# Differential attention: softmax weights left unnormalised by the first map's sum, with the epsilon of the head norm rescaled to match

A Trainium2 kernel in raw Bass, reviewed for correctness before it was run.

## The reference

~~~python
import math
import jax
import jax.numpy as jnp
from jax import lax
import numpy as np
D_MODEL = 1024
BATCH = 1
SEQ = 512
DEPTH = 2
GRID_W = 64
CTX_LEN = 256
N_MIXERS = 4
N_MOD = 9
EPS = 1e-6
ROPE_BASE = 10000.0
Q_BLOCK = 128
NEG_INF = -1e30
D_FF = 2816
POOL_WINDOWS = (2, 4, 8, 16)
POOL_GROUPS = len(POOL_WINDOWS)
POOL_G = D_MODEL // POOL_GROUPS
DIFF_HEADS = 8
DIFF_DH = D_MODEL // (2 * DIFF_HEADS)
MLA_HEADS = 16
MLA_Q_RANK = 384
MLA_KV_RANK = 256
MLA_NOPE = 64
MLA_ROPE = 32
MLA_V = D_MODEL // MLA_HEADS
NA_HEADS = 16
NA_DH = D_MODEL // NA_HEADS
NA_KH = 8
NA_KW = 16
kernel_name = 'hybrid_interleaved_dit_ctx_prefix'
def n_layers_of(m):
    return len(range(m, DEPTH, N_MIXERS))
def rms_norm(x, g):
    xf = x.astype(jnp.float32)
    y = xf * lax.rsqrt(jnp.mean(xf * xf, axis=-1, keepdims=True) + EPS)
    return y.astype(x.dtype) * g
def modulate(x, g, shift, scale):
    return rms_norm(x, g) * (1 + scale) + shift
def swiglu(h, w_in, w_out):
    gate, up = jnp.split(h @ w_in, 2, axis=-1)
    return (jax.nn.silu(gate) * up) @ w_out
def ffn_half_step(xs, md, k, g, w_in, w_out):
    h = modulate(xs, g, md[3 * k], md[3 * k + 1])
    return xs + 0.5 * md[3 * k + 2] * swiglu(h, w_in, w_out)
def axial_rope(n_tok, dim, dtype):
    nf = dim // 4
    inv = ROPE_BASE ** (-jnp.arange(nf, dtype=jnp.float32) / nf)
    t = jnp.arange(n_tok, dtype=jnp.int32)
    pos = jnp.stack([t // GRID_W, t % GRID_W], axis=-1).astype(jnp.float32)
    ang = jnp.broadcast_to(pos[:, :, None, None] * inv, (n_tok, 2, 2, nf)).reshape(n_tok, dim)
    return jnp.cos(ang).astype(dtype), jnp.sin(ang).astype(dtype)
def apply_rope(x, cos, sin):
    n, dim = cos.shape
    nf = dim // 4
    xs = x.reshape(x.shape[:-1] + (2, 2, nf))
    rot = jnp.stack([-xs[..., 1, :], xs[..., 0, :]], axis=-2).reshape(x.shape)
    bshape = (n,) + (1,) * (x.ndim - 3) + (dim,)
    return x * cos.reshape(bshape) + rot * sin.reshape(bshape)
def over_query_blocks(fn, q):
    b, s = q.shape[:2]
    nb = s // Q_BLOCK
    qb = jnp.moveaxis(q.reshape((b, nb, Q_BLOCK) + q.shape[2:]), 1, 0)
    out = lax.map(fn, qb)
    return jnp.moveaxis(out, 0, 1).reshape((b, s) + out.shape[3:])
def softmax_attend(q, k, v, scale):
    s = jnp.einsum('bqhd,bkhd->bhqk', q, k).astype(jnp.float32) * scale
    p = jax.nn.softmax(s, axis=-1).astype(v.dtype)
    return jnp.einsum('bhqk,bkhe->bqhe', p, v)
def pool_mix(h, w, b, scale):
    bsz, n, _ = h.shape
    hf = h.astype(jnp.float32).reshape(bsz, n, POOL_GROUPS, POOL_G)
    cs = jnp.concatenate([jnp.zeros_like(hf[:, :1]), jnp.cumsum(hf, axis=1)], axis=1)
    t = jnp.arange(n)[:, None]
    win = jnp.array(POOL_WINDOWS, dtype=jnp.int32)[None, :]
    lo = jnp.clip(t - win // 2, 0, n)
    hi = jnp.clip(t - win // 2 + win, 0, n)
    grp = jnp.arange(POOL_GROUPS)[None, :]
    mean = (cs[:, hi, grp] - cs[:, lo, grp]) / (hi - lo).astype(jnp.float32)[None, :, :, None]
    d = (mean - hf).astype(h.dtype)
    y = jnp.einsum('bngi,gio->bngo', d, w) + b
    return y.reshape(h.shape) * scale
def diff_project(h, w_qkv, qk_g):
    b, n, _ = h.shape
    qkv = (h @ w_qkv).reshape(b, n, 3, DIFF_HEADS, 2, DIFF_DH)
    q = rms_norm(qkv[:, :, 0], qk_g[0])
    k = rms_norm(qkv[:, :, 1], qk_g[1])
    v = qkv[:, :, 2].reshape(b, n, DIFF_HEADS, 2 * DIFF_DH)
    return q, k, v
def diff_attend(q, k, v, lam):
    s = jnp.einsum('bqhcd,bkhcd->bhcqk', q, k).astype(jnp.float32) * (DIFF_DH ** -0.5)
    p = jax.nn.softmax(s, axis=-1)
    a = (p[:, :, 0] - lam * p[:, :, 1]).astype(v.dtype)
    return jnp.einsum('bhqk,bkhe->bqhe', a, v)
def diff_mixer(hl, hc, w_qkv, qk_g, lam_p, sub_g, w_o, lam_init, want_ctx):
    ql, kl, vl = diff_project(hl, w_qkv, qk_g)
    qc, kc, vc = diff_project(hc, w_qkv, qk_g)
    cos, sin = axial_rope(hl.shape[1], DIFF_DH, hl.dtype)
    ql, kl = apply_rope(ql, cos, sin), apply_rope(kl, cos, sin)
    lp = lam_p.astype(jnp.float32)
    lam = jnp.exp(jnp.sum(lp[0] * lp[1])) - jnp.exp(jnp.sum(lp[2] * lp[3])) + lam_init
    k_all = jnp.concatenate([kl, kc], axis=1)
    v_all = jnp.concatenate([vl, vc], axis=1)
    def finish(o):
        o = rms_norm(o, sub_g) * (1.0 - lam_init)
        return o.reshape(o.shape[0], o.shape[1], D_MODEL) @ w_o
    yl = finish(over_query_blocks(lambda qb: diff_attend(qb, k_all, v_all, lam), ql))
    yc = finish(diff_attend(qc, kc, vc, lam)) if want_ctx else None
    return yl, yc
def mla_project(h, w_dq, q_g, w_uq, w_dkv, kv_g, w_ukv, qk_g):
    b, n, _ = h.shape
    q = (rms_norm(h @ w_dq, q_g) @ w_uq).reshape(b, n, MLA_HEADS, MLA_NOPE + MLA_ROPE)
    q = jnp.concatenate([rms_norm(q[..., :MLA_NOPE], qk_g[0, :MLA_NOPE]),
                         rms_norm(q[..., MLA_NOPE:], qk_g[0, MLA_NOPE:])], axis=-1)
    ckv, k_pe = jnp.split(h @ w_dkv, [MLA_KV_RANK], axis=-1)
    kv = (rms_norm(ckv, kv_g) @ w_ukv).reshape(b, n, MLA_HEADS, MLA_NOPE + MLA_V)
    k_nope = rms_norm(kv[..., :MLA_NOPE], qk_g[1, :MLA_NOPE])
    k_pe = rms_norm(k_pe, qk_g[1, MLA_NOPE:])
    return q, k_nope, k_pe, kv[..., MLA_NOPE:]
def mla_attend(q, k_nope, k_pe, v):
    s = (jnp.einsum('bqhd,bkhd->bhqk', q[..., :MLA_NOPE], k_nope)
         + jnp.einsum('bqhr,bkr->bhqk', q[..., MLA_NOPE:], k_pe)).astype(jnp.float32)
    p = jax.nn.softmax(s * ((MLA_NOPE + MLA_ROPE) ** -0.5), axis=-1).astype(v.dtype)
    return jnp.einsum('bhqk,bkhe->bqhe', p, v)
def mla_mixer(hl, hc, w_dq, q_g, w_uq, w_dkv, kv_g, w_ukv, qk_g, w_o, want_ctx):
    ql, kl_nope, kl_pe, vl = mla_project(hl, w_dq, q_g, w_uq, w_dkv, kv_g, w_ukv, qk_g)
    qc, kc_nope, kc_pe, vc = mla_project(hc, w_dq, q_g, w_uq, w_dkv, kv_g, w_ukv, qk_g)
    cos, sin = axial_rope(hl.shape[1], MLA_ROPE, hl.dtype)
    ql = jnp.concatenate([ql[..., :MLA_NOPE], apply_rope(ql[..., MLA_NOPE:], cos, sin)], axis=-1)
    kl_pe = apply_rope(kl_pe, cos, sin)
    k_nope = jnp.concatenate([kl_nope, kc_nope], axis=1)
    k_pe = jnp.concatenate([kl_pe, kc_pe], axis=1)
    v = jnp.concatenate([vl, vc], axis=1)
    b, n = hl.shape[:2]
    ol = over_query_blocks(lambda qb: mla_attend(qb, k_nope, k_pe, v), ql)
    yl = ol.reshape(b, n, MLA_HEADS * MLA_V) @ w_o
    yc = None
    if want_ctx:
        yc = mla_attend(qc, kc_nope, kc_pe, vc).reshape(b, hc.shape[1], MLA_HEADS * MLA_V) @ w_o
    return yl, yc
def na_project(h, w_qkv, qk_g):
    b, n, _ = h.shape
    qkv = (h @ w_qkv).reshape(b, n, 3, NA_HEADS, NA_DH)
    return rms_norm(qkv[:, :, 0], qk_g[0]), rms_norm(qkv[:, :, 1], qk_g[1]), qkv[:, :, 2]
def na_mixer(hl, hc, w_qkv, qk_g, rpb, w_o, want_ctx):
    ql, kl, vl = na_project(hl, w_qkv, qk_g)
    qc, kc, vc = na_project(hc, w_qkv, qk_g)
    b, n = hl.shape[:2]
    rows = n // GRID_W
    kh = min(NA_KH, rows)
    scale = NA_DH ** -0.5
    qg = ql.reshape(b, rows, GRID_W, NA_HEADS, NA_DH)
    kg = kl.reshape(b, rows, GRID_W, NA_HEADS, NA_DH)
    vg = vl.reshape(b, rows, GRID_W, NA_HEADS, NA_DH)
    col = jnp.arange(GRID_W)
    col_start = jnp.clip(col - NA_KW // 2, 0, GRID_W - NA_KW)
    col_mask = (col[None, :] >= col_start[:, None]) & (col[None, :] < col_start[:, None] + NA_KW)
    col_idx = jnp.clip(col[None, :] - col[:, None] + NA_KW - 1, 0, 2 * NA_KW - 2)
    def row_block(r):
        rs = jnp.clip(r - kh // 2, 0, rows - kh)
        q_r = lax.dynamic_index_in_dim(qg, r, axis=1, keepdims=False)
        k_r = lax.dynamic_slice_in_dim(kg, rs, kh, axis=1)
        v_r = lax.dynamic_slice_in_dim(vg, rs, kh, axis=1).reshape(b, kh * GRID_W, NA_HEADS, NA_DH)
        s_loc = jnp.einsum('bqhd,bikhd->bhqik', q_r, k_r).astype(jnp.float32) * scale
        row_idx = rs + jnp.arange(kh) - r + NA_KH - 1
        bias = rpb[:, row_idx[None, :, None], col_idx[:, None, :]]
        s_loc = jnp.where(col_mask[:, None, :], s_loc + bias.astype(jnp.float32), NEG_INF)
        s_loc = s_loc.reshape(b, NA_HEADS, GRID_W, kh * GRID_W)
        s_ctx = jnp.einsum('bqhd,bkhd->bhqk', q_r, kc).astype(jnp.float32) * scale
        p = jax.nn.softmax(jnp.concatenate([s_loc, s_ctx], axis=-1), axis=-1).astype(vl.dtype)
        return (jnp.einsum('bhqk,bkhe->bqhe', p[..., :kh * GRID_W], v_r)
                + jnp.einsum('bhqk,bkhe->bqhe', p[..., kh * GRID_W:], vc))
    out = lax.map(row_block, jnp.arange(rows, dtype=jnp.int32))
    yl = jnp.moveaxis(out, 0, 1).reshape(b, n, D_MODEL) @ w_o
    yc = None
    if want_ctx:
        yc = softmax_attend(qc, kc, vc, scale).reshape(b, hc.shape[1], D_MODEL) @ w_o
    return yl, yc
def setup_inputs(seed: int = 0) -> dict:
    key = jax.random.key(seed)
    ks = iter(jax.random.split(key, 40))
    D = D_MODEL
    def nrm(shape, s):
        return jax.random.normal(next(ks), shape, jnp.float32) * s
    def gain(shape):
        return 1.0 + nrm(shape, 0.05)
    nA, nB, nC, nD = (n_layers_of(m) for m in range(N_MIXERS))
    return {
        'x': nrm((BATCH, SEQ, D), 1.0),
        'c': nrm((BATCH, D), 1.0),
        'ctx': nrm((BATCH, CTX_LEN, D), 1.0),
        'c_ctx': nrm((D,), 1.0),
        'ada_w': nrm((DEPTH, D, N_MOD * D), 0.5 * D ** -0.5),
        'ada_b': nrm((DEPTH, N_MOD * D), 0.02),
        'norm_g': gain((DEPTH, 3, D)),
        'ffn_w_in': nrm((DEPTH, 2, D, 2 * D_FF), D ** -0.5),
        'ffn_w_out': nrm((DEPTH, 2, D_FF, D), D_FF ** -0.5),
        'pool_w': nrm((nA, POOL_GROUPS, POOL_G, POOL_G), POOL_G ** -0.5),
        'pool_b': nrm((nA, POOL_GROUPS, POOL_G), 0.02),
        'pool_scale': gain((nA, D)),
        'diff_w_qkv': nrm((nB, D, 3 * D), D ** -0.5),
        'diff_qk_g': gain((nB, 2, DIFF_DH)),
        'diff_lambda': nrm((nB, 4, DIFF_DH), 0.1),
        'diff_sub_g': gain((nB, 2 * DIFF_DH)),
        'diff_w_o': nrm((nB, D, D), D ** -0.5),
        'mla_w_dq': nrm((nC, D, MLA_Q_RANK), D ** -0.5),
        'mla_q_g': gain((nC, MLA_Q_RANK)),
        'mla_w_uq': nrm((nC, MLA_Q_RANK, MLA_HEADS * (MLA_NOPE + MLA_ROPE)), MLA_Q_RANK ** -0.5),
        'mla_w_dkv': nrm((nC, D, MLA_KV_RANK + MLA_ROPE), D ** -0.5),
        'mla_kv_g': gain((nC, MLA_KV_RANK)),
        'mla_w_ukv': nrm((nC, MLA_KV_RANK, MLA_HEADS * (MLA_NOPE + MLA_V)), MLA_KV_RANK ** -0.5),
        'mla_qk_g': gain((nC, 2, MLA_NOPE + MLA_ROPE)),
        'mla_w_o': nrm((nC, MLA_HEADS * MLA_V, D), (MLA_HEADS * MLA_V) ** -0.5),
        'na_w_qkv': nrm((nD, D, 3 * D), D ** -0.5),
        'na_qk_g': gain((nD, 2, NA_DH)),
        'na_rpb': nrm((nD, NA_HEADS, 2 * NA_KH - 1, 2 * NA_KW - 1), 0.5),
        'na_w_o': nrm((nD, D, D), D ** -0.5),
    }
def reference(x, c, ctx, c_ctx, ada_w, ada_b, norm_g, ffn_w_in, ffn_w_out,
              pool_w, pool_b, pool_scale,
              diff_w_qkv, diff_qk_g, diff_lambda, diff_sub_g, diff_w_o,
              mla_w_dq, mla_q_g, mla_w_uq, mla_w_dkv, mla_kv_g, mla_w_ukv, mla_qk_g, mla_w_o,
              na_w_qkv, na_qk_g, na_rpb, na_w_o):
    xl, xc = x, ctx
    for i in range(DEPTH):
        m, j = i % N_MIXERS, i // N_MIXERS
        want_ctx = i != DEPTH - 1
        ctx_needed = want_ctx or m != 0
        mod_l = jnp.moveaxis((jax.nn.silu(c) @ ada_w[i] + ada_b[i]).reshape(-1, N_MOD, 1, D_MODEL), 1, 0)
        xl = ffn_half_step(xl, mod_l, 0, norm_g[i, 0], ffn_w_in[i, 0], ffn_w_out[i, 0])
        hl = modulate(xl, norm_g[i, 1], mod_l[3], mod_l[4])
        hc = None
        if ctx_needed:
            mod_c = (jax.nn.silu(c_ctx) @ ada_w[i] + ada_b[i]).reshape(N_MOD, 1, D_MODEL)
            xc = ffn_half_step(xc, mod_c, 0, norm_g[i, 0], ffn_w_in[i, 0], ffn_w_out[i, 0])
            hc = modulate(xc, norm_g[i, 1], mod_c[3], mod_c[4])
        if m == 0:
            yl = pool_mix(hl, pool_w[j], pool_b[j], pool_scale[j])
            yc = pool_mix(hc, pool_w[j], pool_b[j], pool_scale[j]) if want_ctx else None
        elif m == 1:
            yl, yc = diff_mixer(hl, hc, diff_w_qkv[j], diff_qk_g[j], diff_lambda[j], diff_sub_g[j],
                                diff_w_o[j], 0.8 - 0.6 * math.exp(-0.3 * i), want_ctx)
        elif m == 2:
            yl, yc = mla_mixer(hl, hc, mla_w_dq[j], mla_q_g[j], mla_w_uq[j], mla_w_dkv[j], mla_kv_g[j],
                               mla_w_ukv[j], mla_qk_g[j], mla_w_o[j], want_ctx)
        else:
            yl, yc = na_mixer(hl, hc, na_w_qkv[j], na_qk_g[j], na_rpb[j], na_w_o[j], want_ctx)
        xl = xl + mod_l[5] * yl
        xl = ffn_half_step(xl, mod_l, 2, norm_g[i, 2], ffn_w_in[i, 1], ffn_w_out[i, 1])
        if want_ctx:
            xc = xc + mod_c[5] * yc
            xc = ffn_half_step(xc, mod_c, 2, norm_g[i, 2], ffn_w_in[i, 1], ffn_w_out[i, 1])
    return xl
_drawn_inputs = setup_inputs
def setup_inputs(seed=0):
    import zlib
    import numpy as np
    out = dict(_drawn_inputs(seed))
    spreads = {}
    factors = {'pool_b': 8.0,
     'pool_scale': 3.896,
     'diff_qk_g': 7.379,
     'diff_lambda': 3.151,
     'diff_sub_g': 5.537}
    for name, (base, spread) in spreads.items():
        noise = np.random.default_rng([zlib.crc32(name.encode()), seed]).standard_normal(out[name].shape)
        drawn = base * np.exp(spread * noise) if base else spread * noise
        out[name] = jnp.asarray(drawn.astype(out[name].dtype))
    for name, factor in factors.items():
        out[name] = (out[name] * factor).astype(out[name].dtype)
    return out
~~~

## The kernel before

This version passed the check below.

Parts that the change does not touch are left out, as marked.

~~~python
from contextlib import ExitStack
import numpy as np
import concourse.bass as bass
from concourse import mybir
F32 = mybir.dt.float32
F32R = mybir.dt.float32r
BF16 = mybir.dt.bfloat16
ALU = mybir.AluOpType
ACT = mybir.ActivationFunctionType
AX = mybir.AxisListType
P = 128
D = 1024
DC = D // P
NL, NX = 512, 256
NT = NL + NX
GRID_W = 64
D_FF = 2816
FC = D_FF // P
PARTS = 2
FP = FC // PARTS
OUT_PAIRS = DC // 2
PART_PAIRS = FP + OUT_PAIRS
FFN_PAIRS = PARTS * PART_PAIRS
N_MOD = 9
MODC = N_MOD * DC
EPS = 1e-6
WINDOWS = (2, 4, 8, 16)
PAD = max(WINDOWS) // 2
HALO = PAD
BAND = P + 2 * HALO
HEADS = 8
DH = D // (2 * HEADS)
DV = 2 * DH
TT = NT // P
QT = NL // P
LAM_INIT = 0.8 - 0.6 * float(np.exp(-0.3 * 1))
BLKS = (1, 2)
BLK_WHOLE = 3
BLK_PARTS = {1: ((11, 6, 3, 0), (17, 5, 0, 3)),
             2: ((0, 6, 3, 8), (6, 6, 0, 11), (12, 5, 0, 17), (17, 5, 0, 22))}
BLK_AT = {1: PART_PAIRS, 2: 0}
BLK_PAIRS = {k: BLK_AT[k] + BLK_WHOLE + OUT_PAIRS * len(BLK_PARTS[k]) for k in BLKS}
HN = NT // 2
HK = DC // 2
Q = HK * P
PAIR_BLK = FFN_PAIRS + 1 + BLK_PAIRS[1]
PAIR_WO = PAIR_BLK + BLK_PAIRS[2]
PAIR_FFN = (0, FFN_PAIRS + 1, PAIR_BLK, PAIR_WO + OUT_PAIRS)
PAIR_POOL = FFN_PAIRS
PAIRS = PAIR_FFN[3] + FFN_PAIRS
C_ADA_B, C_NORM_G, C_POOL_S = 0, 72, 96
C_POOL_B, C_SUB_G = 96, 104
ADA_CH = 3
ADA_COLS = ADA_CH * P
ADA_N = MODC // ADA_CH
ADA_FIRST = 2 * DC // ADA_CH
GROUPS = DC // 2
GATE_FIRST = 2 * DC
ADA_L0 = ADA_N - ADA_FIRST
ADA_L1 = (7, 15, 0, 2)
ADA_COUNT = (ADA_L0 + ADA_L1[0],) + ADA_L1[1:]
ADA_BASE = tuple(sum(ADA_COUNT[:k]) for k in range(4))
ADA_COL = (0, 2 * P)
HALF_AT = {1: (0, 0), 2: (0, 1), 4: (1, 0), 5: (1, 1)}
FIRST_AT = {2: 0, 5: 1}
OTHER_AT = {3: 0, 6: 1}
LOAD_AT = {3: 1}
PARTS3 = 3
SUM_LAG = 2
# ... lines 70 to 85 left out
def build(nc, x, ctx_in, c, c_ctx, ada_w, ada_b, norm_g, w_in, w_out, pool_w, pool_b, pool_scale,
          w_qkv, qk_g, lam_p, sub_g, w_o, rope, edge, ident_in, out):
    stack = ExitStack()
    with stack:
        def sb(name, shape, dt=F32, on=stack):
            return on.enter_context(nc.sbuf_tensor(name, shape, dt))
        def sem(name):
            return stack.enter_context(nc.semaphore(name))
        xT = sb("xT", [P, DC, NT])
        late = ExitStack()
        ostage = sb("ostage", [P, QT, D], F32, late)
        late.close()
        h_hi = sb("h_hi", [P, DC, NT], F32R)
        h_lo = sb("h_lo", [P, DC, NT], F32R)
        KMAX = 12
        w_raw = sb("w_raw", [P, 2, KMAX * P])
        w_hi = sb("w_hi", [P, 2, KMAX * P], F32R)
        w_lo = sb("w_lo", [P, 2, KMAX * P], F32R)
        ident = sb("ident", [P, P])
        ones = sb("ones", [P, P])
        ones_bf = sb("ones_bf", [P, 2], BF16)
        var = sb("var", [P, 2, TT])
        rms = sb("rms", [P, TT])
        par = sb("par", [P, 2, P])
        cs = sb("cs", [P, 2 * DC])
        mod = sb("mod", [P, 2, MODC])
        amul = sb("amul", [P, 3, 2, DC])
        gate = sb("gate", [P, 3, 2, DC])
        pscl = sb("pscl", [P, 2, DC])
        pbia = sb("pbia", [P, 2, DC])
        rope_sb = sb("rope_sb", [P, QT, 2, DH])
        gqk = sb("gqk", [P, 4, DH])
        lam_sb = sb("lam_sb", [P, 4, DH])
        lam_s = sb("lam_s", [P, 4])
        nlam = sb("nlam", [P, 1])
        subg = sb("subg", [P, 1])
        eps4 = sb("eps4", [P, 4])
        nhalf = sb("nhalf", [P, TT])
        ss = sb("ss", [P, 4, 4])
        rr = sb("rr", [P, 4, 4])
        mx = sb("mx", [P, 2])
        nm = sb("nm", [P, 2, 2])
        zz = sb("zz", [P, 2, 2])
        rz = sb("rz", [P, 2])
        ovar = sb("ovar", [P, QT])
        orms = sb("orms", [P, QT])
        edge_sb = sb("edge_sb", [P, len(WINDOWS), 4, PAD])
        align = sb("align", [P, 8])
        ffn = ExitStack()
        a_hi = sb("a_hi", [P, FP, NT], F32R, ffn)
        a_lo = sb("a_lo", [P, FP, NT], F32R, ffn)
        ffn.close()
        blk = ExitStack()
        KP = BLK_PARTS[2][0][1]
        b_hi = sb("b_hi", [P, KP, NT], F32R, blk)
        b_lo = sb("b_lo", [P, KP, NT], F32R, blk)
        s_part = sb("s_part", [P, 5, HK, HN], F32R, blk)
        s_skip = sb("s_skip", [P, 2 * NT], F32, blk)
        s_last = sb("s_last", [P, HK, HN], F32R, blk)
        p_held = sb("p_held", [P, 2, HN], F32, blk)
        u_held = sb("u_held", [P, 2, HN], F32, blk)
        t_last = sb("t_last", [P, Q], F32, blk)
        wx_hi = sb("wx_hi", [P, Q], F32R, blk)
        wx_lo = sb("wx_lo", [P, Q], F32R, blk)
        blk.close()
        ahead = ExitStack()
        ahead_skip = sb("ahead_skip", [P, 2 * KP * NT + HK * HN], F32, ahead)
        next_raw = sb("next_raw", [P, 2, DC * P], F32, ahead)
        next_w_hi = sb("next_w_hi", [P, 2, DC * P], F32R, ahead)
        next_w_lo = sb("next_w_lo", [P, 2, DC * P], F32R, ahead)
        ahead.close()
        head = ExitStack()
        head_skip = sb("head_skip", [P, 2 * KP * NT], F32, head)
        head_raw = sb("head_raw", [P, DC, 3 * DV], F32, head)
        head_hi = sb("head_hi", [P, DC, 3 * DV], F32R, head)
        head_lo = sb("head_lo", [P, DC, 3 * DV], F32R, head)
        head.close()
        sums = ExitStack()
        sums_skip = sb("sums_skip", [P, 4 * NT], F32, sums)
        s4_f32 = sb("s4_f32", [P, HK, HN], F32, sums)
        sums_gap = sb("sums_gap", [P, 2 * NT], F32, sums)
        sum_f32 = sb("sum_f32", [P, 4, 2, HN], F32, sums)
        sums.close()
        setup = ExitStack()
        first_raw = sb("first_raw", [P, GROUPS, DC, 2, 2 * P], F32, setup)
# ... lines 171 to 215 left out
        HELD = BAND + 2 * HALO
# ... lines 217 to 220 left out
        pu = stack.enter_context(nc.psum_tensor("pu", [P, 4, 512], F32))
        pv = stack.enter_context(nc.psum_tensor("pv", [P, 4, 512], F32))
        def ps(ch, s):
            return pu[:, ch, 0:NL] if s == 0 else pu[:, 2 + ch, 0:NX]
        def wo_banks(ch, s):
            return pv[:, ch, 0:NL]
        SEG = (slice(0, NL), slice(NL, NT))
        HALF = (slice(0, NX), slice(NX, NL))
        class Steps:
            def __init__(self, engine, sem_, base):
                self.engine, self.sem, self.base, self.n = engine, sem_, base, 0
            def __call__(self, i):
                self.n += 1
                i.then_inc(self.sem, 1)
                self.engine.wait_ge(self.sem, self.base + self.n)
        def row_slot(t):
            return t % 2 + 2 * int(t >= QT)
        def norm_rope(engine, step, t):
            g = 0 if t < QT else 2
            v = qkv[:, t, g * DH:2 * DV].rearrange("p (g d) -> p g d", d=DH)
            step(engine.tensor_tensor(v, v, rr[:, row_slot(t), g:4].unsqueeze(2).broadcast_to((P, 4 - g, DH)), ALU.mult))
            if t >= QT:
                engine.tensor_tensor(v, v, gqk[:, g:4, :], ALU.mult).then_inc(k_ctx_ready, 1)
                return
            for w in range(2):
                c_ = qk_c[:, w * DV:(w + 1) * DV].rearrange("p (c d) -> p c d", d=DH)
                engine.tensor_tensor(c_, v[:, 2 * w:2 * w + 2, :], rope_g[:, w, t, 0:1, :].broadcast_to((P, 2, DH)), ALU.mult)
                x_ = qkv[:, t, w * DV:(w + 1) * DV].rearrange("p (c a b d) -> p c a b d", c=2, a=2, b=2)
                o_ = qk_s[:, w * DV:(w + 1) * DV].rearrange("p (c a b d) -> p c a b d", c=2, a=2, b=2)
                sn = rope_g[:, w, t, 1:2, :].rearrange("p c (a b d) -> p c a b d", a=2, b=2)
                for b in range(2):
                    last = engine.tensor_tensor(o_[:, :, :, b, :], x_[:, :, :, 1 - b, :],
                                                sn[:, :, :, b, :].broadcast_to((P, 2, 2, DH // 4)), ALU.mult)
            step(last)
            engine.tensor_tensor(qkv[:, t, 0:2 * DV], qk_c[:], qk_s[:], ALU.add).then_inc(qk_ready, 1)
        def copy_out(engine, done, run, t):
            j0, j1 = OUT_RUNS[run]
            engine.wait_ge(ot_done, QT * run + t + 1)
            src, dst = pv[:, t, 0:(j1 - j0) * P], ostage[:, t, j0 * P:j1 * P]
            i = engine.activation(dst, src, ACT.Copy) if done is not o_late[0] else engine.tensor_copy(dst, src)
            i.then_inc(done, 1)
        A_STEPS = 2 * QT + (TT - QT)
        B_STEPS = 5 * QT
        in_x = [sem(f"in_x{t}") for t in range(TT)]
        in_cond = sem("in_cond")
        in_par = sem("in_par")
        in_par2 = sem("in_par2")
        par_z = sem("par_z")
        par_t = sem("par_t")
        par_ready = sem("par_ready")
        cond_t = sem("cond_t")
        cs_ready = sem("cs_ready")
        xt_done = sem("xt_done")
        x_ready = sem("x_ready")
        first_in = [sem(f"first_in{g}") for g in range(GROUPS)]
        first_done = sem("first_done")
        first_mod = sem("first_mod")
        x_squares = sem("x_squares")
        ada_in = [sem(f"ada_in{i}") for i in range(2)]
        ada_half = [sem(f"ada_half{i}") for i in range(2)]
        ada_step = sem("ada_step")
        part_ready = sem("part_ready")
        rest_ready = sem("rest_ready")
        ada_red = sem("ada_red")
        mod_step = sem("mod_step")
        raw_ready = [sem(f"raw_ready{i}") for i in range(2)]
        hi_ready = [sem(f"hi_ready{i}") for i in range(2)]
        split_ready = [sem(f"split_ready{i}") for i in range(2)]
        unit_done = [sem(f"unit_done{i}") for i in range(2)]
        psum_used = [sem(f"psum_used{i}") for i in range(2)]
        acthi_ready = sem("acthi_ready")
        act_ready = sem("act_ready")
        sq_ready = sem("sq_ready")
        sqa_step = sem("sqa_step")
        tail_lat = sem("tail_lat")
        tail_add = sem("tail_add")
        bias_ready = [sem(f"bias_ready{i}") for i in range(2)]
        var_done = sem("var_done")
        var_part = sem("var_part")
        var_ready = sem("var_ready")
# ... lines 301 to 353 left out
        nm_ready = sem("nm_ready")
        exp_done = sem("exp_done")
        mix_step = sem("mix_step")
        a_ready = sem("a_ready")
# ... lines 358 to 364 left out
        ostat_done = sem("ostat_done")
        ovar_ready = sem("ovar_ready")
        orms_ready = sem("orms_ready")
        ors_done = sem("ors_done")
# ... lines 369 to 371 left out
        FIRST_BANK = [pu[:, 0], pu[:, 1], pv[:, 2], pv[:, 3], pu[:, 2], pu[:, 3]]
        aw = [t[:].rearrange("p a b -> p (a b)").rearrange("p (k c) -> p k c", k=DC) for t in (w_raw, w_hi, w_lo)]
        KEYS = NT // 2
        def scores(c):
            return pu[:, 2 * c:2 * c + 2, 0:KEYS]
        OUT_RUNS = ((0, DC - 4), (DC - 4, DC - 2), (DC - 2, DC))
        EARLY = (DC - 2) * P
        N_COND, N_PAR, N_PAR2 = 3, 7, 7
        TQ = (("q", 0, QT, pv[:, 2]), ("k", 0, QT, pv[:, 3]), ("k", QT, TT, pu[:, 1]))
        def u_banks(g, s):
            return ((pu[:, 0], pu[:, 1]), (pu[:, 2], pv[:, 3]))[g % 2] if s == 0 else ((pu[:, 0],), (pu[:, 2],))[g % 2]
        def y_bank(g, o, s):
            return (pu[:, 3, 0:NL], pv[:, 2, 0:NL])[o] if s == 0 else (pv[:, 3], pu[:, 1])[g % 2][:, o * NX:(o + 1) * NX]
        def u_before(g, s):
            return 2 * g if s == 0 else 8 + g
# ... lines 387 to 390 left out
        POOL_NORM = 2
        TAILS = (1, 3, 4, 5)
        WIDE = (3, 4)
# ... lines 394 to 397 left out
        def wide_bank(c, s):
            return pu[:, c, SEG[0]] if s == 0 else pv[:, 3 - c, 0:NX] if c < 2 else pu[:, c, 0:NX]
        def last_slot(t, ch, k):
            return t[:, ch, KMAX // 2 * P:(KMAX // 2 + k) * P]
# ... lines 402 to 417 left out
        def tail_bank(i, ch, s):
            return ps(ch, s) if i < 5 else pu[:, ch, HALF[s]]
        def wide_k(i):
            return BLK_PARTS[WIDE.index(i) + 1][-1][1]
        def tail_pair(i):
            return (PAIR_WO + OUT_PAIRS if i == 5 else PAIR_FFN[TAILS.index(i) + 1] - int(i == 1)  if i < 4 else PAIR_WO) - 1
        NORM_LAYER = (0, 0, 0, 1, 1, 1)
        NORM_K = (0, 1, 2, 0, 1, 2)
        NORM_N = (NT, NT, NT, NT, NT, NL)
        FFN_N = (NT, NT, NT, NL)
        FFN_NORM = (1, 3, 4)
        FFN_IN = (0, 2, 3, 5)
        GATE, UP = 0, 1
# ... lines 431 to 433 left out
        BLK_HALF = (slice(0, HN), slice(HN, NT))
# ... lines 435 to 587 left out
        def _(gp):
            nc.gpsimd.memset(pstage[:], 0.0).then_inc(par_z, 1)
            nc.gpsimd.memset(ones[:], 1.0).then_inc(const_ready, 1)
            nc.gpsimd.memset(eps4[:], EPS).then_inc(const_ready, 1)
            nc.gpsimd.memset(nhalf[:], -0.5).then_inc(const_ready, 1)
            nc.gpsimd.memset(ones_bf[:], 1.0).then_inc(const_ready, 1)
            gp.wait_ge(const_ready, 4)
            def add(i, step, r, x0, x1):
                if adds_before(i) + step:
                    gp.wait_ge(sqa_step, adds_before(i) + step)
                nc.gpsimd.tensor_tensor(sqa[:, r], x0, x1, ALU.add).then_inc(sqa_step, 1)
            def sum_chunks(i, at={}):
# ... lines 600 to 683 left out
            def out_rms(g):
                gp.wait_ge(ovar_ready, g + 1)
                nc.gpsimd.tensor_tensor(orms[:], ovar[:], nhalf[:, 0:QT], ALU.pow).then_inc(orms_ready, 1)
            def attn_pool(h, do_c):
                step = Steps(gp, qk_step, A_STEPS * h)
                for t in range(TT):
                    if t == TT - 1 and do_c:
                        out_rms(h - 2)
                    inv_rms(h, t)
                    norm_rope(nc.gpsimd, step, t)
            step = Steps(gp, qk_step, A_STEPS - (TT - QT))
            for t in range(TT):
                if 2 <= t < QT:
                    gp.wait_ge(rope_step, 2 * (t - 1))
                inv_rms(0, t)
                if t >= QT:
                    norm_rope(nc.gpsimd, step, t)
            gp.wait_ge(rope_step, 2 * QT)
            attn_pool(1, False)
# ... lines 703 to 709 left out
        def _(act):
# ... lines 711 to 859 left out
            def block_silu(g, half):
                if half == 0:
                    act.wait_ge(blk_done, 7 * g + P2 + 1)
                    act.activation(sil[:, BLK_HALF[0]], pu[:, 0, 0:HN], ACT.Silu).then_inc(blk_sil, 1)
                else:
                    act.wait_ge(blk_u, 5 * g + C21 + 1)
# ... lines 866 to 873 left out
            def block_pair_act(g, f, first, nxt, sums=False):
# ... lines 875 to 877 left out
                if not first:
                    block_silu(g - 1, 1)
                block_hold(g, 0, pu[:, 0], P1)
                if sums:
                    act.wait_ge(blk_sum, 16 * sums)
# ... lines 883 to 893 left out
                if nxt is None:
                    block_w_hi(g + 1, P2)
                block_hold(g, 1, pu[:, 2], P5)
                if nxt is None:
                    block_w_hi(g + 1, P5)
# ... lines 899 to 1006 left out
                    t0 = 2 * b + QT * s_
                    act.activation(usb[:, g % 2, t0:t0 + 2, :], bank.rearrange("p (t o) -> p t o", t=2),
                                   ACT.Copy).then_inc(u_out, 1)
            def pool_squares(g, s_):
                for ch in range(2):
                    m = 2 * g + ch
                    act.wait_ge(pt_ready, pt_before(g, s_) + ch + 1)
                    if m >= 2:
                        act.wait_ge(sqa_step, adds_before(POOL_NORM) + 6 * s_ + max(m - 2, 1))
                    act.activation(sq[:, ch, SEG[s_]], xT[:, m, SEG[s_]], ACT.Square).then_inc(sq_ready, 1)
            def project_act(h, t):
                n = TT * h + t
                act.wait_ge(qkv_done, n + 1)
                if not (isinstance(h, int) and h == 0):
                    act.wait_ge(tq_done, 3 * h)
                    act.wait_ge(v_split, h)
                at = 0 if t < QT else DV
                bank = FIRST_BANK[t] if isinstance(h, int) and h == 0 else pv[:, t % 2]
                act.activation(qkv[:, t, at:], bank[:, at:3 * DV], ACT.Copy).then_inc(qkv_out, 1)
                if isinstance(h, int) and h == 0 and t >= QT:
                    return
                square_act(h, t)
            def square_act(h, t):
                n = TT * h + t
                at = 0 if t < QT else DV
                act.wait_ge(qkv_out, n + 1)
                if not (isinstance(h, int) and h == 0 and t < 2):
                    act.wait_ge(ss_ready, n - 1)
                act.activation(qk_sq[:, t % 2, at:2 * DV], qkv[:, t, at:2 * DV], ACT.Square,
                               scale=DH ** -0.5).then_inc(qsq_ready, 1)
            def exp_act(g, i):
                n = QT * g + i
                act.wait_ge(a_ready, n + 1)
                for c in range(2):
                    act.wait_ge(nm_ready, 2 * n + c + 1)
                    act.activation(e[:, i % 2, c, :].rearrange("p (b k) -> p b k", b=2), scores(c), ACT.Exp,
                                   scale=DH ** -0.5, bias=nm[:, i % 2, c:c + 1],
                                   accum_out=zz[:, i % 2, c:c + 1]).then_inc(exp_done, 1)
            def weights_hi(g, i):
                for b in range(2):
                    act.wait_ge(ta_done, 2 * (QT * g + i) + b + 2)
                    act.activation(aT_hi[:, 3 * b:3 * b + 3, i * P:(i + 1) * P],
                                   pv[:, 2 + b, 0:3 * P].rearrange("p (k q) -> p k q", k=3), ACT.Copy).then_inc(ta_hi, 1)
            def head_w_hi(h):
                act.wait_ge(aw_ready, 48 * h)
                for b in range(2):
                    half_w_hi(b)
            def out_square(g):
                act.wait_ge(oT_ready, g + 2)
                act.wait_ge(ors_done, g + 1)
                act.activation(ob[:], oT[:, bass.ds(g, 1), :].rearrange("p o q -> p (o q)"), ACT.Square).then_inc(osq_ready, 1)
            def out_hi(g):
                act.wait_ge(on_ready, g + 3)
                act.activation(h_hi[:, g, 0:NL], oT[:, g, :], ACT.Copy).then_inc(onh_ready, 1)
            def attn_act(h, do_a, do_b, do_c):
                g = h - 1
                if do_c:
                    out_square(h - 2)
                if not do_a:
                    out_hi(2)
                for s in range(TT):
                    if do_a:
                        project_act(h, s)
                    if do_b and 1 <= s <= QT:
                        weights_hi(g, s - 1)
                    if do_b and s < QT:
                        exp_act(g, s)
                    if not do_a and s < QT - 1:
                        out_hi(s + 3)
                if do_a:
                    if not (isinstance(h, int) and h in (0, HEADS - 1)):
                        act.wait_ge(qkv_done, TT * (h + 1))
                        head_w_hi(h + 1)
                    elif h:
                        act.wait_ge(qkv_done, TT * HEADS)
# ... lines 1082 to 1088 left out
                if not do_a:
                    out_hi(HEADS - 2)
                    act.wait_ge(pv_done, HEADS)
                    act.wait_ge(ors_done, HEADS)
                    act.activation(ob[:], pu[:, 0, :], ACT.Square).then_inc(osq_ready, 1)
                if do_b:
                    act.wait_ge(pv_done, g + 1)
                    act.activation(oT[:, bass.ds(g, 1), :].rearrange("p o q -> p (o q)"), pu[:, 0, :],
                                   ACT.Copy).then_inc(oT_ready, 1)
                if do_a:
# ... lines 1099 to 1116 left out
            act.activation(cs[:], pv[:, 1, 0:2 * DC], ACT.Silu).then_inc(cs_ready, 1)
            act.sem_inc(exp_done, 4)
            act.sem_inc(oT_ready, 1)
            for t in range(TT):
# ... lines 1121 to 1123 left out
                act.activation((sq, xn)[t % 2][:].rearrange("p a b -> p (a b)")[:, 0:D], xstage[:, t, :], ACT.Square,
                               accum_out=var[:, 0, t:t + 1]).then_inc(x_squares, 1)
            for ch in range(2):
                split_hi(ch, 0, DC)
# ... lines 1128 to 1155 left out
        def _(pe):
# ... lines 1157 to 1338 left out
            def block_pe(k):
# ... lines 1340 to 1344 left out
                def product(g, p):
# ... lines 1346 to 1349 left out
                    for j in range(HK):
                        for i, (w_, x_) in enumerate(((hi, x_hi), (hi, x_lo), (lo, x_hi))):
                            last = pe.matmul(pu[:, bank_of[p], 0:HN], w_[:, j, :], x_[:, j, :], start=(not adds and j == 0 and i == 0),
                                             stop=(j == HK - 1 and i == 2), skip_group_check=True)
                    last.then_inc(blk_done, 1)
# ... lines 1355 to 1488 left out
            def score(g, i):
                for c in range(2):
                    pe.wait_ge(exp_done, 2 * (QT * g + i) + c + 3)
                    if i == 0:
                        pe.wait_ge(oT_ready, g + 1)
                        pe.wait_ge(on_ready, g + 1)
                        pe.wait_ge(tq_split, 3 * (g + 1))
                for b in range(2):
                    ks = slice(b * KEYS, (b + 1) * KEYS)
                    for n, (q_, k_) in enumerate(((qT_hi, kT_hi), (qT_hi, kT_lo), (qT_lo, kT_hi))):
                        for c in range(2):
                            d = slice(c * DH, (c + 1) * DH)
                            last = pe.matmul(pu[:, 2 * c + b, 0:KEYS], q_[d, i * P:(i + 1) * P], k_[d, ks],
                                             start=(n == 0), stop=(n == 2))
                            if b == 1 and n == 2:
# ... lines 1504 to 1511 left out
            def values(g):
                pe.wait_ge(ta_split, 2 * QT * (g + 1) + 2)
                pe.wait_ge(v_split, g + 1)
                pe.wait_ge(exp_done, 2 * QT * (g + 1) + 4)
                for k in range(TT):
                    for n, (v_, a_) in enumerate(((vs_hi, aT_hi), (vs_hi, aT_lo), (vs_lo, aT_hi))):
                        last = pe.matmul(pu[:, 0, :], v_[:, k, :], a_[:, k, :], start=(k == 0 and n == 0),
                                         stop=(k == TT - 1 and n == 2))
                last.then_inc(pv_done, 1)
# ... lines 1521 to 1530 left out
            def out_sums(g):
                pe.wait_ge(osq_ready, g + 1)
                pe.wait_ge(exp_done, 2 * QT * (h_of(g) + 1) + 4)
                for t in range(QT):
                    last = pe.matmul(pu[:, 3, t:t + 1], ob[:, t * P:(t + 1) * P], ones[:, 0:1], start=True, stop=True)
                last.then_inc(ostat_done, 1)
            def h_of(g):
                return g if isinstance(g, int) and g == HEADS - 1 else g + 1
            def out_spread(g):
                pe.wait_ge(orms_ready, g + 1)
                for t in range(QT):
                    last = pe.matmul(pu[:, 2, t * P:(t + 1) * P], orms[:, t:t + 1].broadcast_to((P, P)), ident[:],
                                     start=True, stop=True)
                last.then_inc(ors_done, 1)
            def out_chunk(j, chs=(0, 1)):
# ... lines 1546 to 1550 left out
                for ch in chs:
                    last = chunk(ch, j, DC, h_hi[:, j], h_lo[:, j], NL, wo_banks)
                    if j == HEADS - 1:
                        last.then_inc(unit_done[ch], 1)
            def attn_pe(h, do_b, do_a, do_c, ahead=0):
                g = h - 1
                for s in range(TT - 1):
# ... lines 1558 to 1569 left out
                    if not do_a and s == 0:
                        out_chunk(0)
                    if do_b and s < QT:
                        score(g, s)
                    if not do_a and s == 0:
                        out_chunk(1)
                    if do_b and 1 <= s <= QT:
                        turn_weights(g, s - 1)
                    if not do_a and 1 <= s < QT:
# ... lines 1579 to 1581 left out
                else:
                    out_chunk(QT + 1)
                    out_spread(h - 2)
                if do_b:
                    values(g)
                if do_c and do_a:
# ... lines 1588 to 1705 left out
        def _(dve):
# ... lines 1707 to 1783 left out
            def block_c21(g):
                block_u(g, sil[:, BLK_HALF[1]], P4, pu[:, 3], u_held[:, 0], U2)
                dve.tensor_tensor(prod[:, BLK_HALF[1]], u_held[:, 1], p_held[:, 1], ALU.add).then_inc(blk_u, 1)
            def block_prod(g, half):
# ... lines 1788 to 1801 left out
            def block_pair_dve(g, f, count, first, nxt, sums=False):
# ... lines 1803 to 1820 left out
                dve.wait_ge(blk_held, 2 * g + 1)
                block_u(g, u_held[:, 0], P6, pu[:, 1], p_held[:, 0], None)
                if nxt is None:
                    block_w_lo(g + 1, P6)
# ... lines 1825 to 1827 left out
                else:
                    split_lo(0, *nxt)
                block_u(g, u_held[:, 1], P7, pu[:, 3], u_held[:, 0], U2)
                if nxt is None:
                    block_w_lo(g + 1, P7)
                else:
                    split_lo(1, *nxt)
                block_u(g, prod[:, BLK_HALF[0]], P3, pu[:, 2], u_held[:, 0], U2)
                block_prod(g, 0)
            def block_sums(k, jj):
# ... lines 1838 to 2010 left out
            def norm_rms(i, s_):
                t0, t1 = tiles(i, s_)
                n = 2 * (i - 1) + s_ + 1
                dve.wait_ge(var_done, n)
                dve.tensor_scalar(var[:, 0, t0:t1], sum_cols(s_)[:, t0:t1], 1.0 / D, EPS, ALU.mult, ALU.add).then_inc(var_part, 1)
                dve.wait_ge(var_part, n)
                dve.scalar_tensor_tensor(var[:, 1, t0:t1], sum_cols(s_)[:, TT + t0:TT + t1], 1.0 / D, var[:, 0, t0:t1], ALU.mult,
# ... lines 2018 to 2114 left out
                return last
            mod_steps = [0]
            def mod_link(i):
                i.then_inc(mod_step, 1)
                mod_steps[0] += 1
                dve.wait_ge(mod_step, mod_steps[0])
            def second_mods():
                for s_ in range(2):
                    last = dve.tensor_copy(mod[:, s_, 0:ADA_CH * ADA_L1[0]], lam_sb[:, s_, 0:ADA_CH * ADA_L1[0]])
                mod_link(last)
                add_bias(1, ADA_CH * ADA_L1[0], MODC - ADA_CH * ADA_L1[3])
                mod_link(scales(1, (0, 1, 2)))
                mod_link(gates(1, (0, 1)))
            def sum_squares(h, t):
                n = TT * h + t
                g = 0 if t < QT else 2
                dve.wait_ge(qsq_ready, n + 1)
                if not (isinstance(h, int) and h == 0 and t < 2):
                    dve.wait_ge(rr_ready, n - 1)
                dve.tensor_reduce(ss[:, row_slot(t), g:4], qk_sq[:, t % 2, g * DH:2 * DV].rearrange("p (g d) -> p g d", d=DH),
                                  AX.X, ALU.add).then_inc(ss_ready, 1)
            def row_max(step, g, i):
                for c in range(2):
                    n = 2 * (QT * g + i) + c
                    dve.wait_ge(s_done, n + 1)
                    step(dve.tensor_reduce(mx[:, c:c + 1], scores(c), AX.XY, ALU.max))
                    dve.wait_ge(exp_done, n + 1)
                    dve.tensor_scalar(nm[:, i % 2, c:c + 1], mx[:, c:c + 1], -DH ** -0.5, None, ALU.mult).then_inc(nm_ready, 1)
            def weights_lo(g, i):
                for b in range(2):
                    dve.wait_ge(ta_hi, 2 * (QT * g + i) + b + 1)
                    o = (slice(None), slice(3 * b, 3 * b + 3), slice(i * P, (i + 1) * P))
                    dve.tensor_tensor(aT_lo[o], pv[:, 2 + b, 0:3 * P].rearrange("p (k q) -> p k q", k=3),
                                      aT_hi[o].bitcast(F32), ALU.subtract).then_inc(ta_split, 1)
            def combine(step, g, i):
                n = QT * g + i
                dve.wait_ge(exp_done, 2 * n + 6)
                step(dve.reciprocal(rz[:], zz[:, i % 2, :]))
                step(dve.tensor_tensor(rz[:, 1:2], rz[:, 1:2], nlam[:], ALU.mult))
                step(dve.tensor_scalar(e[:, i % 2, 1, :], e[:, i % 2, 1, :], rz[:, 1:2], None, ALU.mult))
                dve.wait_ge(ta_done, 2 * n + 1)
                dve.scalar_tensor_tensor(a[:], e[:, i % 2, 0, :], rz[:, 0:1], e[:, i % 2, 1, :], ALU.mult,
                                         ALU.add).then_inc(a_ready, 1)
                dve.wait_ge(a_ready, n + 3)
            def head_w_lo(h, b, of=aw):
                dve.wait_ge(aw_hi, 2 * h + b + 1)
                k = slice(b * DC // 2, (b + 1) * DC // 2)
                dve.tensor_tensor(of[2][:, k, :], of[0][:, k, :], of[1][:, k, :].bitcast(F32),
                                  ALU.subtract).then_inc(aw_split, 1)
            def out_var(g):
                dve.wait_ge(ostat_done, g + 1)
                dve.tensor_scalar(ovar[:], pu[:, 3, 0:QT], 1.0 / DV, EPS, ALU.mult, ALU.add).then_inc(ovar_ready, 1)
            def out_norm(g):
                dve.wait_ge(ors_done, g + 2)
                o = oT[:, bass.ds(g, 1), :].rearrange("p o q -> p (o q)")
                dve.scalar_tensor_tensor(o, o, subg[:], pu[:, 2, :], ALU.mult, ALU.mult).then_inc(on_ready, 1)
            def out_lo(g):
                dve.wait_ge(onh_ready, g + 1)
                dve.tensor_tensor(h_lo[:, g, 0:NL], oT[:, g, :], h_hi[:, g, 0:NL].bitcast(F32), ALU.subtract).then_inc(on_split, 1)
            rope_link = Steps(dve, rope_step, 0)
            def attn_dve(h, do_a, do_b, do_c):
                g = h - 1
                step = Steps(dve, mix_step, B_STEPS * g)
                for s in range(TT):
                    ctx_early = isinstance(h, int) and h == 0 and s >= QT
                    if ctx_early:
                        sum_squares(h, s)
                    if isinstance(h, int) and h == 0 and 2 <= s:
                        dve.wait_ge(rr_ready, s - 1)
                        norm_rope(dve, rope_link, s - 2)
                    first = do_a and do_b and not do_c and s == 0
                    if do_a and not first and not ctx_early:
                        sum_squares(h, s)
                    if do_c and s == QT and do_a:
                        out_var(h - 2)
                    if do_b and s < QT:
                        row_max(step, g, s)
                    if first:
                        sum_squares(h, s)
                    if not do_a and s == QT:
                        out_var(h - 2)
                        out_lo(QT + 1)
                    if do_b and 1 <= s <= QT:
                        weights_lo(g, s - 1)
                    if not do_a and s < QT - 1:
                        out_lo(s + 2)
                    if do_b and s < QT:
                        combine(step, g, s)
                if isinstance(h, int) and h == HEADS - 1:
                    for ch in range(2):
                        split_lo(ch, PAIR_WO, DC)
                    for j in range(2):
                        out_lo(j)
                more = do_a and not (isinstance(h, int) and h in (0, HEADS - 1))
                if more:
                    head_w_lo(h + 1, 0)
                if do_c:
                    out_norm(h - 2)
                if more:
                    head_w_lo(h + 1, 1)
                if do_a:
                    for b, (w, t0, t1, bank) in enumerate(TQ):
                        dve.wait_ge(tq_hi, 3 * h + b + 1)
                        lo, hi = (qT_lo, qT_hi) if w == "q" else (kT_lo, kT_hi)
                        dve.tensor_tensor(lo[:, t0 * P:t1 * P], bank[:, 0:(t1 - t0) * P],
                                          hi[:, t0 * P:t1 * P].bitcast(F32), ALU.subtract).then_inc(tq_split, 1)
                    dve.wait_ge(v_hi, h + 1)
                    dve.tensor_tensor(vs_lo[:], qkv[:, :, 2 * DV:], vs_hi[:].bitcast(F32), ALU.subtract).then_inc(v_split, 1)
            for ch in range(2):
                dve.sem_inc(split_ready[ch], 1)
                dve.sem_inc(psum_used[ch], 1)
                dve.sem_inc(ada_half[ch], 1)
            for c in range(4):
                dve.sem_inc(blk_free[c], 1)
            dve.sem_inc(ada_step, 1)
            dve.sem_inc(part_ready, 1)
            dve.sem_inc(act_ready, 1)
            dve.sem_inc(a_ready, 2)
            dve.sem_inc(ta_split, 2)
            dve.sem_inc(on_ready, 2)
            dve.sem_inc(qk_step, A_STEPS - (TT - QT))
            for j in range(DC):
                if j == DC - 2:
                    dve.wait_ge(x_squares, TT)
                    for s_ in range(2):
                        t0, t1 = tiles(0, s_)
                        dve.tensor_scalar(var[:, 1, t0:t1], var[:, 0, t0:t1], 1.0 / D, EPS, ALU.mult, ALU.add).then_inc(var_ready, 1)
                dve.wait_ge(xt_done, j + 1)
                dve.tensor_copy(xT[:, j, 0:NL], ps(j % 2, 0))
# ... lines 2244 to 2290 left out
            dve.wait_ge(lam_step, 3)
            dve.tensor_tensor(nlam[:], lam_s[:, 3:4], lam_s[:, 2:3], ALU.subtract).then_inc(lam_step, 1)
            dve.wait_ge(lam_step, 4)
            dve.tensor_scalar(nlam[:], nlam[:], -LAM_INIT, None, ALU.add).then_inc(lam_step, 1)
            dve.wait_ge(lam_step, 5)
            attn_dve(1, True, True, False)
# ... lines 2297 to 2314 left out
_INS = ['x', 'ctx', 'c', 'c_ctx', 'ada_w', 'ada_b', 'norm_g', 'ffn_w_in', 'ffn_w_out', 'pool_w', 'pool_b',
# ... lines 2316 to 2332 left out
def kernel(**inputs):
# ... lines 2334 to 2338 left out
    for name, a in named:
        arrays[f"in_{name}"] = a
        args.append(nc.dram_tensor(f"in_{name}", a.shape, mybir.dt.from_np(a.dtype), kind="ExternalInput").ap())
    out = nc.dram_tensor("out_0", (1, NL, D), F32, kind="ExternalOutput").ap()
# ... lines 2343 to 2346 left out
~~~

## The change

The combine step used to build e0/z0 − lam·e1/z1, with a full-width in-place scaling of the second map. It now builds e0 − lam·(z0/z1)·e1, which is z0 times the old weights, in one full-width instruction after two [P,1] instructions. The per-head RMS norm that follows cancels a per-query factor, provided its epsilon becomes EPS·z0². The exponent sums therefore get one slot per query tile (`zz` as [P, QT, 2]), and `keep_eps` stores EPS·z0² in `ez` for `out_var`.

~~~diff
--- before.py
+++ after.py
@@ -124,14 +124,14 @@
         ss = sb("ss", [P, 4, 4])
         rr = sb("rr", [P, 4, 4])
         mx = sb("mx", [P, 2])
         nm = sb("nm", [P, 2, 2])
-        zz = sb("zz", [P, 2, 2])
+        zz = sb("zz", [P, QT, 2])
+        ez = sb("ez", [P, QT])
         rz = sb("rz", [P, 2])
         ovar = sb("ovar", [P, QT])
         orms = sb("orms", [P, QT])
         edge_sb = sb("edge_sb", [P, len(WINDOWS), 4, PAD])
-        align = sb("align", [P, 8])
         ffn = ExitStack()
         a_hi = sb("a_hi", [P, FP, NT], F32R, ffn)
         a_lo = sb("a_lo", [P, FP, NT], F32R, ffn)
         ffn.close()
@@ -259,9 +259,9 @@
             src, dst = pv[:, t, 0:(j1 - j0) * P], ostage[:, t, j0 * P:j1 * P]
             i = engine.activation(dst, src, ACT.Copy) if done is not o_late[0] else engine.tensor_copy(dst, src)
             i.then_inc(done, 1)
         A_STEPS = 2 * QT + (TT - QT)
-        B_STEPS = 5 * QT
+        B_STEPS = 4 * QT + 1
         in_x = [sem(f"in_x{t}") for t in range(TT)]
         in_cond = sem("in_cond")
         in_par = sem("in_par")
         in_par2 = sem("in_par2")
@@ -1040,9 +1040,9 @@
                 for c in range(2):
                     act.wait_ge(nm_ready, 2 * n + c + 1)
                     act.activation(e[:, i % 2, c, :].rearrange("p (b k) -> p b k", b=2), scores(c), ACT.Exp,
                                    scale=DH ** -0.5, bias=nm[:, i % 2, c:c + 1],
-                                   accum_out=zz[:, i % 2, c:c + 1]).then_inc(exp_done, 1)
+                                   accum_out=zz[:, i, c:c + 1]).then_inc(exp_done, 1)
             def weights_hi(g, i):
                 for b in range(2):
                     act.wait_ge(ta_done, 2 * (QT * g + i) + b + 2)
                     act.activation(aT_hi[:, 3 * b:3 * b + 3, i * P:(i + 1) * P],
@@ -2148,13 +2148,12 @@
                                       aT_hi[o].bitcast(F32), ALU.subtract).then_inc(ta_split, 1)
             def combine(step, g, i):
                 n = QT * g + i
                 dve.wait_ge(exp_done, 2 * n + 6)
-                step(dve.reciprocal(rz[:], zz[:, i % 2, :]))
-                step(dve.tensor_tensor(rz[:, 1:2], rz[:, 1:2], nlam[:], ALU.mult))
-                step(dve.tensor_scalar(e[:, i % 2, 1, :], e[:, i % 2, 1, :], rz[:, 1:2], None, ALU.mult))
+                step(dve.reciprocal(rz[:, 0:1], zz[:, i, 1:2]))
+                step(dve.scalar_tensor_tensor(rz[:, 1:2], zz[:, i, 0:1], rz[:, 0:1], nlam[:], ALU.mult, ALU.mult))
                 dve.wait_ge(ta_done, 2 * n + 1)
-                dve.scalar_tensor_tensor(a[:], e[:, i % 2, 0, :], rz[:, 0:1], e[:, i % 2, 1, :], ALU.mult,
+                dve.scalar_tensor_tensor(a[:], e[:, i % 2, 1, :], rz[:, 1:2], e[:, i % 2, 0, :], ALU.mult,
                                          ALU.add).then_inc(a_ready, 1)
                 dve.wait_ge(a_ready, n + 3)
             def head_w_lo(h, b, of=aw):
                 dve.wait_ge(aw_hi, 2 * h + b + 1)
@@ -2162,9 +2161,12 @@
                 dve.tensor_tensor(of[2][:, k, :], of[0][:, k, :], of[1][:, k, :].bitcast(F32),
                                   ALU.subtract).then_inc(aw_split, 1)
             def out_var(g):
                 dve.wait_ge(ostat_done, g + 1)
-                dve.tensor_scalar(ovar[:], pu[:, 3, 0:QT], 1.0 / DV, EPS, ALU.mult, ALU.add).then_inc(ovar_ready, 1)
+                dve.scalar_tensor_tensor(ovar[:], pu[:, 3, 0:QT], 1.0 / DV, ez[:], ALU.mult, ALU.add).then_inc(ovar_ready, 1)
+            def keep_eps(step):
+                z0 = zz[:, :, 0:1].rearrange("p t o -> p (t o)")
+                step(dve.scalar_tensor_tensor(ez[:], z0, EPS, z0, ALU.mult, ALU.mult))
             def out_norm(g):
                 dve.wait_ge(ors_done, g + 2)
                 o = oT[:, bass.ds(g, 1), :].rearrange("p o q -> p (o q)")
                 dve.scalar_tensor_tensor(o, o, subg[:], pu[:, 2, :], ALU.mult, ALU.mult).then_inc(on_ready, 1)
@@ -2193,8 +2195,10 @@
                         sum_squares(h, s)
                     if not do_a and s == QT:
                         out_var(h - 2)
                         out_lo(QT + 1)
+                    if do_b and s == QT:
+                        keep_eps(step)
                     if do_b and 1 <= s <= QT:
                         weights_lo(g, s - 1)
                     if not do_a and s < QT - 1:
                         out_lo(s + 2)
~~~

## The check

The check is the build for the chip, then a run in the instruction-level simulator with its race detector on. The run must end, and the outputs must be finite and agree with the reference within bounds. The ways it can end:

A. it passes
B. a data race: two accesses to the same memory (SBUF, PSUM or DRAM) that nothing orders, a PSUM bank conflict among them
C. a semaphore race: a wait that different increments can meet, or an increment or clear that is not ordered with a wait and can change what the wait sees
D. deadlock or hang: instructions wait on each other for ever, whether the build finds the cycle, the simulator stops, or the run times out
E. NaN or inf turns up in an output or on the way
F. wrong values: finite, but they differ from the reference by more than the check allows
G. a read of memory that was never written or still holds another tile's data, or an access out of bounds
H. the build refuses the kernel: no space, an operand or instruction that the hardware rules do not allow, or a check of the builder such as low-precision accumulation
I. the chip stops the program with an error

## The review, before the run

**Algebra.** `nlam` is −lam. `rz[:, 0:1]` is 1/z1 and `rz[:, 1:2]` is z0·(1/z1)·nlam. The last instruction gives e1·rz1 + e0 = z0·(p0 − lam·p1).

The head output is then z0·o, and its mean square plus EPS·z0² is z0²·(mean(o²) + EPS). `orms` removes z0 exactly. With the maximum subtracted, z0 lies between 1 and 768, so nothing overflows in fp32 and the hi/lo split keeps its relative accuracy.

**Layout.** `out_sums` puts query t·128+p at `pu[p, 3, t]`. The accumulator writes the same query's sum to `zz[p, t, 0]`, so `ez[:]` lines up element by element. `out_var` has one PSUM input and one SBUF input, which the Trainium skill's "PSUM — Partial Sum Buffer" allows.

**Steps.** Per tile, `row_max` makes two steps and `combine` now makes two. With one `keep_eps` per head this is 4·4+1 = 17, equal to `B_STEPS = 4 * QT + 1`. The base `B_STEPS * g` therefore stays exact on every trip. In the shown code only the DVE increments and waits on `mix_step`.

**zz, write to read.** `exp_done` starts at 4. For i = 3, `dve.wait_ge(exp_done, 2 * n + 6)` asks for 8g+12 = 4+8(g+1), so all eight exponentials of head g are complete before `keep_eps` at s == QT.

**zz, read to rewrite.** The next head's `exp_act` waits `nm_ready, 2 * n + c + 1`. That increment comes from a DVE instruction after `keep_eps`, whose completion `step` already waited for. The `combine` reads are covered the same way.

**ez.** In trip h, `out_var(h - 2)` reads the old value, then `keep_eps` writes head h−1. The next reader is `out_var(h - 1)` one trip later. At h = 1 there is only the write. At h = 8, `out_var(6)` precedes the write for head 7, which leaves it for the tail. Write-before-read is closed by `step`.

The read in `out_var` followed by the write in `keep_eps` has no semaphore between them. Both are on the in-order DVE queue, and the earlier instruction reads first. The hazard that the Trainium skill's "VectorE: DVE Perf Modes" documents is the opposite one, a read after a write. A detector that treats this direction as unordered would report it.

**e, a and rz.** The DVE no longer writes `e`. ACT refills a slot only after `a_ready, n + 1`, which with the initial 2 means the combine two tiles earlier is done. `a` is protected by `ta_done, 2 * n + 1`. `rz` is rewritten only after `a_ready, n + 3` has been waited for. The two dependent [P,1] instructions each go through `step`. `nlam` is ready through `lam_step` 5.

**SBUF.** `zz` grows by 16 bytes per partition, `ez` adds 16, and dropping `align` returns 32. With 32-byte padding per tensor the net is also zero. Only `rz`, `ovar`, `orms` and `edge_sb` move, by 32 bytes, and the overlaid regions keep their addresses. `align` appears in no shown line except its allocation.

**Uninitialised reads.** All four columns of `zz` are written before `keep_eps`, and `ez` is written before `out_var(0)`. No wait gains a new dependence on another engine, so no cycle appears.

**Least trust.** `zz[:, :, 0:1].rearrange("p t o -> p (t o)")` merges a stride-2 dimension with a length-1 dimension. The result is a valid [128, 4] pattern with step 2, but a merge that insists on contiguity without skipping length-1 dimensions would refuse to build. The unguarded reuse of `ez` comes second.

Chances: A 76%, B 8%, C 1%, D 1%, E 1%, F 4%, G 1%, H 7%, I 1%.

Forecast: A.

## The result

The version failed with a data race.

~~~text
RaceCondition: Single-core race (core 0)
WRITE(ez) without proper synchronization with prior op READ(ez) which is DVE instruction #2082, but this WRITE is only synchronized with DVE instructions through #2080.
Prior Instruction I-16926 : DVE TensorScalarPtr wait:S[ostat_done]>=R[DVE_tmp_16739] out=[dt.float32@ovar_set:[[4, 128], [1, 4]]] in=[dt.float32@pu_set+1536:[[2048, 128], [1, 4]], 0.0078125, dt.float32@ez_set:[[4, 128], [1, 4]]] op0=AluOpType.mult reverse0=False op1=AluOpType.add reverse1=False apply_transpose=False is_tensor_scalar_addr=False is_scalar_tensor_tensor=True is_tensor_tensor_scan=False negate_second_output=False  update:S[ovar_ready]++1
Current Instruction I-16927 : DVE TensorScalarPtr out=[dt.float32@ez_set:[[4, 128], [1, 4]]] in=[dt.float32@zz_set:[[8, 128], [2, 4]], 0.000001, dt.float32@zz_set:[[8, 128], [2, 4]]] op0=AluOpType.mult reverse0=False op1=AluOpType.mult reverse1=False apply_transpose=False is_tensor_scalar_addr=False is_scalar_tensor_tensor=True is_tensor_tensor_scan=False negate_second_output=False  update:S[mix_step]++1
~~~

## The repair

A later version passed the same check. Against the failing version:

~~~diff
--- before.py
+++ after.py
@@ -2157,19 +2157,21 @@
                 dve.wait_ge(a_ready, n + 3)
             def head_w_lo(h, b, of=aw):
                 dve.wait_ge(aw_hi, 2 * h + b + 1)
                 k = slice(b * DC // 2, (b + 1) * DC // 2)
                 dve.tensor_tensor(of[2][:, k, :], of[0][:, k, :], of[1][:, k, :].bitcast(F32),
                                   ALU.subtract).then_inc(aw_split, 1)
             def out_var(g):
                 dve.wait_ge(ostat_done, g + 1)
                 dve.scalar_tensor_tensor(ovar[:], pu[:, 3, 0:QT], 1.0 / DV, ez[:], ALU.mult, ALU.add).then_inc(ovar_ready, 1)
-            def keep_eps(step):
+            def keep_eps(step, g, held):
+                if held:
+                    dve.wait_ge(ovar_ready, g)
                 z0 = zz[:, :, 0:1].rearrange("p t o -> p (t o)")
                 step(dve.scalar_tensor_tensor(ez[:], z0, EPS, z0, ALU.mult, ALU.mult))
             def out_norm(g):
                 dve.wait_ge(ors_done, g + 2)
                 o = oT[:, bass.ds(g, 1), :].rearrange("p o q -> p (o q)")
                 dve.scalar_tensor_tensor(o, o, subg[:], pu[:, 2, :], ALU.mult, ALU.mult).then_inc(on_ready, 1)
             def out_lo(g):
                 dve.wait_ge(onh_ready, g + 1)
                 dve.tensor_tensor(h_lo[:, g, 0:NL], oT[:, g, :], h_hi[:, g, 0:NL].bitcast(F32), ALU.subtract).then_inc(on_split, 1)
@@ -2190,22 +2192,22 @@
                     if do_c and s == QT and do_a:
                         out_var(h - 2)
                     if do_b and s < QT:
                         row_max(step, g, s)
                     if first:
                         sum_squares(h, s)
                     if not do_a and s == QT:
                         out_var(h - 2)
                         out_lo(QT + 1)
-                    if do_b and s == QT:
-                        keep_eps(step)
                     if do_b and 1 <= s <= QT:
                         weights_lo(g, s - 1)
+                    if do_b and s == QT:
+                        keep_eps(step, g, do_c)
                     if not do_a and s < QT - 1:
                         out_lo(s + 2)
                     if do_b and s < QT:
                         combine(step, g, s)
                 if isinstance(h, int) and h == HEADS - 1:
                     for ch in range(2):
                         split_lo(ch, PAIR_WO, DC)
                     for j in range(2):
                         out_lo(j)
~~~

## Why

**Fault.** The change gives `ez` one slot. `out_var(h - 2)` reads it, and `keep_eps` in the same trip overwrites it with the values of head h−1. Nothing makes the DVE wait for the read to complete before it issues the write.

At s == QT the failing code reads:

`out_var(h - 2)`
`if do_b and s == QT:`
`keep_eps(step)`

`keep_eps` has no wait before its write. `step` puts `then_inc` on the write and then waits for that same write, so it orders later instructions only. `out_var` raises `ovar_ready`, and in the shown code only the GpSimd's `out_rms` waits on it, not the DVE.

**How the message arises.** The two instructions are adjacent, I-16926 and I-16927. The branch with `do_a` false would put `out_lo(QT+1)` between them, so this is the `do_a` branch. The wait value `R[DVE_tmp_16739]` is a register, which points to a trip with a run-time h. Which trip is not shown.

In that branch, the last wait of the DVE on its own work is `dve.wait_ge(a_ready, n + 3)`, at the end of `combine` for s = QT−1. `a_ready` starts at 2, so that value is the completion of that very combine. Two DVE instructions follow before the write: the `tensor_reduce` of `sum_squares(h, s)`, then `out_var`.

If the combine is #2080, these are #2081 and #2082. That fits "synchronized with DVE instructions through #2080" and "DVE instruction #2082". The waits on `qsq_ready`, `rr_ready` and `ostat_done` cannot help, because each is met before the instruction of `out_var` starts.

Before the change the epsilon was the immediate `EPS`, so there was no buffer to overwrite.

**Repair.** The curing lines are `if held:` and `dve.wait_ge(ovar_ready, g)`. `out_var(k)` brings `ovar_ready` to k+1, so `out_var(h - 2)` brings it to h−1 = g. The wait is thus met exactly when the read of `ez` in this trip has completed. This is real ordering by the reader's own completion, so it removes the fault and does not merely silence the report.

`held` is `do_c`. At h = 1 `do_c` is False, no `out_var` has run, and the wait is skipped. It cannot hang, because the increment comes from an earlier instruction on the same queue.

Moving `keep_eps` below `weights_lo` is not what orders the accesses. In the shown code the `ta_hi` waits lead back to the ACT and PE work on the weights, not to `out_var`. The move puts two subtractions between read and wait, so the wait probably costs little. The move alone, and the wait without the move, are both not run. `mix_step` counts do not change, since no other step on that semaphore occurs at s == QT.

**Not settled.** The run stopped at this race. Whether the last trip, with `out_lo(QT+1)` between the two, would also have been reported is not shown. That trip has no wait on `out_var` in the shown code either. The repaired version passed, so nothing else in the change stood in the way.

## On a chip

Nothing shown measures harm from a write that follows a read on the same Vector queue. The Trainium skill's "VectorE: DVE Perf Modes" says that an instruction that is not held may start before earlier ones have finished, but the stale data it reports as measured on one engine is for a read after a write. If the write did overtake the read, `out_var` would use the epsilon of the next head; whether it can is open.

## The review in hindsight

The review found the exact pair and named the cause, yet chose A with 8% on B. The step that went wrong is: "Both are on the in-order DVE queue, and the earlier instruction reads first." It argued from what the engine would probably do, although the check runs with a race detector on. The next sentences say that "A detector that treats this direction as unordered would report it", and then leave the question open.

The code could have tilted it. `combine` ends with `dve.wait_ge(a_ready, n + 3)`, a DVE wait on the DVE's own instruction. The review itself credited that wait with protecting `rz`: "`rz` is rewritten only after `a_ready, n + 3` has been waited for." That is the same hazard, a DVE read followed by a DVE write, and there the kernel guards it. Counting the DVE instructions after that wait gives `sum_squares` and then `out_var`, so the read of `ez` has no later wait before the write.

The review put least trust in the `rearrange`. The tool shows it lowered to `[2, 4]` as expected.

The algebra and the `B_STEPS` count hold up: the repair leaves both alone, and the repaired version passed.

## What to carry to other kernels

When a change turns a constant into a buffer with one slot, list the last read before each rewrite as well as the first read after it. The race detector here reported a Vector-engine write that followed a Vector-engine read with no completed wait between them; program order did not count. Find the last of the engine's own instructions whose completion it has waited for, then see whether the reader lies after that instruction. A step helper that waits after its own instruction does not protect what that instruction overwrites.
